# Gated attention layer with top-k key index, pooling branch and output

A Trainium2 kernel in Tile, and a series of changes to it. Each change is traced through the code, then its result is given.

The kernel projects the normalised input, selects keys per query block with a small indexer while it computes a pooling branch, and then runs attention and the output projection. In `phase_attention` each block of 128 queries forms two units, and `flat` lists every pair of unit and key tile `kt` up to the unit's own block. One step issues, in code order, `ahead` (loads and transposes), `reach` (row maxima on TensorE and VectorE), `flip` (mask transposes), the deferred calls in `pend`, then `logits`, and `values` two steps behind. TensorE writes the PSUM tags `st`, `ps` and `pv`; ScalarE and VectorE empty them, and GpSimd adds the exponentials into `ACC`. Row sums go through `sums`, `inverse` and `close`, and the semaphores are derived from the tiles each instruction touches, while `tc.manual_schedule()` keeps the written order.

## The inputs

The reference program's inputs, by name, type and shape:

~~~text
x: float32 [1, 4096, 1024]
positions: int32 [1, 4096]
norm_g: float32 [1, 1024]
w_in: float32 [1, 1024, 4648]
merge_bias: float32 [1, 2, 1024]
q_norm_g: float32 [1, 64]
k_norm_g: float32 [1, 64]
pool_w: float32 [1, 4, 128, 128]
pool_scale: float32 [1, 512]
w_branch_a: float32 [1, 512, 1024]
w_branch_b: float32 [1, 512, 1024]
w_out: float32 [1, 1024, 1024]
~~~

## The kernel

This version passes the check below. Parts that the changes do not touch are left out, as marked.

~~~python
import math
from contextlib import ExitStack
from statistics import NormalDist
import numpy as np
import concourse.bass as bass
import concourse.tile as tile
from concourse import mybir
F32 = mybir.dt.float32
F32R = mybir.dt.float32r
BF = mybir.dt.bfloat16
I32 = mybir.dt.int32
U8 = mybir.dt.uint8
AF = mybir.ActivationFunctionType
OP = mybir.AluOpType
AX = mybir.AxisListType
PSUM = bass.MemoryType.PSUM
DRAM = bass.MemoryType.DRAM
S, D, P = 4096, 1024, 128
NB = S // P
KT = D // P
CH = 512
NCH = S // CH
EPS = 1e-6
C_Q, C_K, C_V, C_QI, C_KI, C_WI = 0, 512, 640, 768, 1024, 1056
C_ZA, C_U, C_ZB, C_GA, C_GB = 1064, 1576, 2088, 2600, 3624
NROW = 1064
INV_FREQ = [1.0, 0.1939227432012558, 0.03760603070259094, 0.007292664609849453,
# ... lines 28 to 30 left out
TWO_PI = (6.28125, 0.0019350051879882812, 3.019813448190689e-07, 1.0253376606378076e-11)
MAGIC = 12582912.0
LAG = 2
SB = 3
TB = 6
FL = 4
FB = 0
FD = 4
FE = 2
AL = 4
AP = 6
AD = 10
SPD = 1
QB = 3
BB = 2
BTL = 5
EV = 2048
PB = 1
SGB = 4
SGN = 1
WR = 2
WWAIT = 5
RL = 4
RLAG = 1
CHN = 4.0
SLK = 0.3
BKE = 2.0
BKA = 1.5
BKD = 3.0
PSS = 0.2
AHEAD = 0.03
def bc(ap, shape):
    return ap.to_broadcast(shape)
class K:
    def __init__(self, tc, a):
        self.tc, self.nc, self.a = tc, tc.nc, a
        self.es = ExitStack()
        self.cp = self.es.enter_context(tc.tile_pool(name="consts", reuse_waits="tile", bufs=1))
        self.dp = self.es.enter_context(tc.tile_pool(name="scratch", bufs=1, space=DRAM))
    def consts(self):
        nc, cp, a = self.nc, self.cp, self.a
        self.esi = ExitStack()
        ci = self.ci = self.esi.enter_context(self.tc.tile_pool(name="constsi", reuse_waits="tile", bufs=1))
        self.flag = cp.tile([P, NB], F32, name="flag")
        self.es1 = ExitStack()
        c1 = self.es1.enter_context(self.tc.tile_pool(name="consts1", reuse_waits="tile", bufs=1))
        ii = c1.tile([P, P], I32, name="ii")
        nc.gpsimd.iota(ii, pattern=[[1, P]], base=0, channel_multiplier=-1)
        self.ident = cp.tile([P, P], F32, name="ident")
        nc.vector.tensor_scalar(self.ident, ii, 0.0, None, op0=OP.is_equal)
        self.kis = ci.tile([P, S], F32R, name="kis")
        self.wi = ci.tile([P, NB, 8], F32, name="wi")
        self.qn2 = ci.tile([P, NB, 9], F32, name="qn2")
        self.cst = cp.tile([P, a["cst"].shape[1]], F32, name="cst")
        self.trig = c1.tile([P, NB, 24], F32, name="trig")
        self.col = cp.tile([P, 28], F32, name="col")
        self.gqk = c1.tile([P, 10, 64], F32, name="gqk")
    def tables(self, pt):
        nc, a = self.nc, self.a
        with self.tc.tile_pool(name="prep", reuse_waits="tile", bufs=1) as sp:
            rows = sp.tile([28, P], F32, name="rows")
# ... lines 92 to 94 left out
            pos_i = sp.tile([NB, P], I32, name="pos_i")
            nc.sync.dma_start(pos_i, a["positions"].rearrange("o (t p) -> (o t) p", p=P))
            gq = sp.tile([P, 2, 64], F32, name="gq")
# ... lines 98 to 104 left out
            pos_f = sp.tile([NB, P], F32, name="pos_f")
# ... lines 106 to 109 left out
            pos = sp.tile([P, NB], F32, name="pos")
            nc.vector.tensor_copy(pos, pt[:, 32:64])
            sh = [P, NB, 12]
            ang = sp.tile(sh, F32, name="ang")
            nc.vector.tensor_tensor(ang, bc(pos[:, :, None], sh), bc(self.cst[:, None, 0:12], sh), op=OP.mult)
            n = sp.tile(sh, F32, name="n")
            nc.vector.tensor_scalar(n, ang, 1.0 / (2 * math.pi), MAGIC, op0=OP.mult, op1=OP.add)
            nc.vector.tensor_scalar(n, n, -MAGIC, None, op0=OP.add)
            nh = sp.tile(sh, F32, name="nh")
            nc.vector.tensor_scalar(nh, n, 1.0 / 2048, MAGIC, op0=OP.mult, op1=OP.add)
            nc.vector.tensor_scalar(nh, nh, -MAGIC, 2048.0, op0=OP.add, op1=OP.mult)
            nl = sp.tile(sh, F32, name="nl")
# ... lines 122 to 126 left out
            r2 = sp.tile([P, NB, 24], F32, name="r2")
            nc.vector.tensor_copy(r2[:, :, 12:24], ang)
            nc.vector.tensor_scalar(r2[:, :, 0:12], ang, math.pi / 2, None, op0=OP.add)
            w = sp.tile([P, NB, 24], F32, name="w")
# ... lines 131 to 136 left out
    def rsqrt(self, pool, v, shape):
        nc = self.nc
        y = pool.tile(shape, F32, name="rsq_y")
        t = pool.tile(shape, F32, name="rsq_t")
        nc.scalar.activation(t, v, AF.Sqrt)
        nc.vector.reciprocal(y, t)
        nc.gpsimd.tensor_tensor(t, y, y, op=OP.mult)
        nc.gpsimd.tensor_tensor(t, t, v, op=OP.mult)
        nc.gpsimd.tensor_scalar(t, t, -0.5, 1.5, op0=OP.mult, op1=OP.add)
        nc.gpsimd.tensor_tensor(v, y, t, op=OP.mult)
    def mm3(self, out, lh, ll, rh, rl, kt):
        nc = self.nc
        for k in range(kt):
            nc.tensor.matmul(out, lh(k), rh(k), start=(k == 0), stop=False)
            nc.tensor.matmul(out, lh(k), rl(k), start=False, stop=False)
            nc.tensor.matmul(out, ll(k), rh(k), start=False, stop=(k == kt - 1))
    def phase1(self):
        nc, tc, a = self.nc, self.tc, self.a
        self.rowD = self.dp.tile([S, NROW], F32, name="rowD")
        self.hD = [self.dp.tile([NB, P, KT, P], F32, name=f"hD{i}") for i in range(2)]
        w_in = a["w_in"][0]
        xf = a["x"][0]
        with ExitStack() as es:
            sp = es.enter_context(tc.tile_pool(name="p1", reuse_waits="tile", bufs=2))
            esx = ExitStack()
            xp = esx.enter_context(tc.tile_pool(name="p1x", reuse_waits="tile", bufs=2, side="right"))
            wp = es.enter_context(tc.tile_pool(name="p1w", reuse_waits="tile", bufs=1))
            pp = es.enter_context(tc.tile_pool(name="p1ps", reuse_waits="tile", bufs=2, space=PSUM))
            X, H, M, R, W = {}, {}, {}, {}, {}
            gn = xp.tile([P, D], F32, name="gn", bufs=1)
            def ep():
                esx.close()
                self.esr = ExitStack()
                self.early = self.esr.enter_context(tc.tile_pool(name="a2e", reuse_waits="tile", bufs=2, side="right"))
                self.on_early(0)
            def load_x(t):
                X[t] = xp.tile([P, D], F32, name="x", bufs=5)
                nc.sync.dma_start(X[t], xf[t * P:(t + 1) * P])
            def stats(t):
                rs = sp.tile([P, 1], F32, name="rs", bufs=3)
                sq = xp.tile([P, D], BF, name="sq")
                nc.scalar.activation(sq, X[t], AF.Square, accum_out=rs)
                nc.vector.tensor_scalar(rs, rs, 1.0 / D, EPS, op0=OP.mult, op1=OP.add)
                self.rsqrt(sp, rs, [P, 1])
                nc.vector.scalar_tensor_tensor(X[t], X[t], rs, gn, op0=OP.mult, op1=OP.mult)
            def transp(t, f):
                if f == 0:
                    H[t] = (sp.tile([P, KT, P], F32R, name="hh", bufs=3), sp.tile([P, KT, P], F32R, name="hl", bufs=3))
                h, l = H[t]
                pt = pp.tile([P, 4, P], F32, name="pt")
# ... lines 187 to 195 left out
            def project(t, key, c0=0, c1=None):
                if t not in M:
                    M[t] = (pp.tile([P, 1024], F32, name="ma"), pp.tile([P, 512], F32, name="mb"))
                hh, hl = H[t]
                wh, wl = W[key]
                c1 = c1 or wh.shape[2]
                m, o = {"q": (M[t][0], 0), "kv": (M[t][0], 512), "i": (M[t][1], 0)}[key]
                self.mm3(m[:, o + c0:o + c1], lambda k: hh[:, k], lambda k: hl[:, k], lambda k: wh[:, k, c0:c1],
                         lambda k: wl[:, k, c0:c1], KT)
            def evac(t):
                ma, mb = M.pop(t)
                r = sp.tile([P, NROW], F32, name="row", bufs=3)
                qk = ma[:, 0:640].rearrange("p (h d) -> p h d", d=64)
                sq = sp.tile([P, 10, 64], F32, name="sqk")
                nc.scalar.activation(sq, qk, AF.Square)
                ss = sp.tile([P, 10], F32, name="ss")
# ... lines 212 to 220 left out
                for v, h, half, o in ((rq, 10, 8, 0), (ri, 9, 4, 8)):
                    sh = [P, h, 2, half]
                    x12 = v[:, :, 0:2 * half].rearrange("p h (s e) -> p h s e", s=2)
                    mc = sp.tile(sh, F32, name=f"mc{half}")
                    ms = sp.tile(sh, F32, name=f"ms{half}")
# ... lines 226 to 233 left out
            def index_key(t):
                r = R.pop(t)
                si = sp.tile([P, 9, 32], F32, name="si")
# ... lines 237 to 239 left out
                k4 = sp.tile([P, 4, 32], F32, name="k4")
                nc.gpsimd.tensor_copy(k4, bc(r[:, None, C_KI:C_KI + 32], [P, 4, 32]))
                pk = pp.tile([P, 4, P], F32, name="pt")
# ... lines 243 to 248 left out
            def weights(key, c0, w):
                hi = wp.tile([P, KT, w], F32R, name=f"w{key}h")
                lo = wp.tile([P, KT, w], F32R, name=f"w{key}l")
                W[key] = (hi, lo)
                todo = []
                for o in range(0, w, 128):
                    e = min(w, o + 128)
                    raw = xp.tile([P, KT, 128], F32, name="wraw", bufs=WR)
                    nc.sync.dma_start(raw[:, :, :e - o], w_in[:, c0 + o:c0 + e].rearrange("(k p) c -> p k c", p=P))
                    todo.append((slice(o, e), raw[:, :, :e - o]))
                def part():
                    q, r = todo.pop(0)
                    nc.scalar.activation(hi[:, :, q], r, AF.Copy)
                    nc.vector.tensor_tensor(lo[:, :, q], r, hi[:, :, q].bitcast(F32), op=OP.subtract)
                return part
            load_x(0)
            grow = xp.tile([1, D], F32, name="grow", bufs=1)
            nc.sync.dma_start(grow, a["norm_g"])
            one = xp.tile([1, P], F32, name="one", bufs=1)
# ... lines 268 to 274 left out
            pg = pp.tile([P, 1024], F32, name="ma")
# ... lines 276 to 303 left out
            self.tables(pp.tile([P, 512], F32, name="pt"))
# ... lines 305 to 331 left out
    def on_early(self, part):
        nc, a = self.nc, self.a
        if part == 0:
            self.first_w = []
            self.first_h = self.load_h(self.early, 0, 2 * P, 1)
        for c0 in ((C_U, C_ZB), (C_GA, C_GA + P), (C_GA + 2 * P,))[part]:
            raw = self.early.tile([P, KT, P], F32, name="wraw", bufs=2)
            nc.sync.dma_start(raw, a["w_in"][0, :, c0:c0 + P].rearrange("(k p) c -> p k c", p=P))
            self.first_w.append(self.split(self.early, raw, [P, KT, P], "wg", bufs=5))
    def load_h(self, pool, c, w, bufs):
        r = w // P
        out = []
        for i in range(2):
            t = pool.tile([P, r, KT, P], F32R, name=f"h{i}", bufs=bufs)
            self.nc.sync.dma_start(t.bitcast(F32), self.hD[i][c * r:(c + 1) * r].rearrange("t p k n -> p t k n"))
            out.append(t)
        return out
    def split(self, pool, src, shape, name, bufs=2):
        nc = self.nc
        h = pool.tile(shape, F32R, name=name + "h", bufs=bufs)
        l = pool.tile(shape, F32R, name=name + "l", bufs=bufs)
        nc.scalar.activation(h, src, AF.Copy)
        nc.vector.tensor_tensor(l, src, h.bitcast(F32), op=OP.subtract)
        return h, l
    def guess(self, room, pc):
        nc = self.nc
        used = 0
        def take(*sh):
            nonlocal used
            n = math.prod(sh)
            t = room[:, used:used + n]
            used += n
            return t if len(sh) == 1 else t.rearrange("p (a b) -> p a b", b=sh[1])
        self.T0 = self.ci.tile([P, NB], F32, name="T0")
        self.SL = self.ci.tile([P, NB], F32, name="SL")
# ... lines 367 to 404 left out
    def phase_index(self):
        nc, tc, a = self.nc, self.tc, self.a
        v = nc.vector
        self.biasD = self.dp.tile([NB, P, S], BF, name="biasD")
        self.gD = self.dp.tile([20, P, S], F32, name="gD")
        self.bD = [self.dp.tile([4, P, S], F32, name=f"bD{i}") for i in range(2)]
        w_in = a["w_in"][0]
        es = ExitStack()
        sp = es.enter_context(tc.tile_pool(name="a2", reuse_waits="tile", bufs=2))
        rp = es.enter_context(tc.tile_pool(name="a2r", reuse_waits="tile", bufs=1))
        pp = es.enter_context(tc.tile_pool(name="a2ps", reuse_waits="tile", bufs=2, space=PSUM))
        es.enter_context(tc.manual_schedule())
        v.memset(self.flag, 0.0)
        RING = 9984
        ring = rp.tile([P, RING], F32, name="ring")
# ... lines 420 to 430 left out
        pend = []
        def later(n, f, *args):
            pend.append((now + n, f, args))
        def due():
            for x in [x for x in pend if x[0] <= now]:
                pend.remove(x)
                x[1](*x[2])
        clk = {"pe": 0.0, "act": 0.0, "dve": 0.0, "pool": 0.0}
        def use(eng, cost, dep=0.0):
            clk[eng] = max(clk[eng], dep) + cost
            return clk[eng]
        Q = {}
        def prep(b):
            q = sp.tile([P, 256], F32, name="qi")
            nc.sync.dma_start(q, self.rowD[b * P:(b + 1) * P, C_QI:C_QI + 256])
            t = sp.tile([P, 8, P], F32R, name="qT")
            yield
            q4 = [sp.tile([P, 4, 4, 32], F32, name="q4", bufs=2) for _ in range(2)]
            for f in range(2):
                nc.gpsimd.tensor_copy(q4[f], bc(q[:, f * P:(f + 1) * P].rearrange("p (h d) -> p h d", d=32)
                                                [:, :, None, :], [P, 4, 4, 32]))
                use("pool", 1.1)
            yield
            yield
            for f in range(2):
                yield
                pt = pp.tile([P, 4, P], F32, name="pt", bufs=1)
                for h in range(4):
                    nc.tensor.transpose(pt[:, h], q4[f][:, h].rearrange("p r d -> p (r d)"), self.ident)
                tp = use("pe", 0.44)
                yield
                sl = t[:, f * 4:f * 4 + 4]
                use("dve", 0.6, use("act", 0.48, tp) + 0.2)
                nc.scalar.activation(sl, pt, AF.Copy)
                v.tensor_tensor(sl[64:], pt[64:], sl[64:].bitcast(F32), op=OP.subtract)
            Q[b] = t
        def scores(b):
            L = P * (b + 1)
# ... lines 469 to 471 left out
            def piece(o, h):
                n = min(1024, L - o)
                ps = pp.tile([P, 1024], F32, name="ps")
# ... lines 475 to 480 left out
                def relu():
                    rl = sp.tile([P, 1024], F32, name="rl", bufs=RL)
                    nc.scalar.activation(rl[:, :n], ps[:, :n], AF.Relu)
                    ps_free[me] = t = use("act", 0.05 + n * 0.834e-3, max(tp + 0.2, rl_free[-RL]))
                    rl_free.append(t + 2.0)
                    later(1, add, rl, len(rl_free) - 1, t)
                def add(rl, k, t):
                    nonlocal last
                    rl_free[k] = use("dve", 0.13 + n * 1.04e-3, t + 0.2)
                    v.scalar_tensor_tensor(acc[:, o:o + n], rl[:, :n], self.wi[:, b, h:h + 1], acc[:, o:o + n],
                                           op0=OP.mult, op1=OP.add)
                    last -= 1
                    if last == 0:
                        v.memset(acc[0:64, L - 64:L], -3e38)
                        ready.add(b)
# ... lines 496 to 515 left out
        def evals(g):
            return sum(-(-P * (b + 1) // EV) for b in g)
        def topk(g):
# ... lines 519 to 521 left out
            T = sp.tile([P, 8], F32, name="tk_t")[:, :n]
            A = sp.tile([P, 2, 8], F32, name="tk_a")[:, :, :n]
            B = sp.tile([P, 2, 8], F32, name="tk_b")[:, :, :n]
            cur = sp.tile([P, 2, 8], F32, name="tk_c")[:, :, :n]
            dd = sp.tile([P, 2, 8], F32, name="tk_d")[:, :, :n]
            n_e = max(-(-P * (b + 1) // EV) for b in g)
            s4 = sp.tile([P, 4, 8], F32, name="tk_s")
            ss = s4[:, 0, :n]
            r1 = sp.tile([P, 8], F32, name="tk_r")[:, :n]
            r2 = sp.tile([P, 8], F32, name="tk_q")[:, :n]
            x1 = sp.tile([P, 8], F32, name="tk_x")[:, :n]
            x2 = sp.tile([P, 8], F32, name="tk_y")[:, :n]
            it = sp.tile([P, 8], F32, name="tk_i")[:, :n]
            mk = sp.tile([P, 6, 8], I32, name="tk_m")
            nd, hi, lo, s1, s2 = (mk[:, i, :n] for i in range(5))
            z0 = sp.tile([P, 8], F32, name="tk_z")[:, :n]
# ... lines 538 to 547 left out
            for i in range(7):
                SG = {}
                for j, b in enumerate(g):
                    L = P * (b + 1)
                    sg = SG[b] = sp.tile([P, S], mybir.dt.float8e4, name="sg", bufs=SGN)
# ... lines 553 to 603 left out
        def finish(b, j, sg, T, ss):
            L = P * (b + 1)
            acc = where[b]
            n_p = -(-L // 1024)
            v9 = sp.tile([P, 9], F32, name="v9")
            cand = sp.tile([P, 32], F32, name="cand")
            v.tensor_copy(v9[:, 0:1], T[:, j:j + 1])
            for p in range(n_p):
                o = p * 1024
                n = min(1024, L - o)
                z = sp.tile([P, 1024], F32, name="rl", bufs=RL)
# ... lines 615 to 620 left out
            sel = sp.tile([P, 4], F32, name="sel")
            j9 = sp.tile([P, 9], F32, name="j9")
# ... lines 623 to 627 left out
            for p in range(n_p):
                o = p * 1024
                n = min(1024, L - o)
                bt = sp.tile([P, 1024], BF, name="bt", bufs=2)
# ... lines 632 to 642 left out
        mraw = sp.tile([P, 4, P], F32, name="sgm", bufs=SGB)
        nc.sync.dma_start(mraw, a["pool_w"][0].rearrange("g p c -> p g c"))
        for g in range(4):
            wm.append(self.split(rp, mraw[:, g], [P, P], f"wm{g}", bufs=1))
            hl = rp.tile([P, 16], F32, name=f"halo{g}")
            nc.gpsimd.memset(hl, 0.0)
            halo.append(hl)
        def pool(c, g, pu, pz):
            win = 2 << g
            u = sp.tile([P, 16 + w2], F32, name="u", bufs=PB)
            nc.gpsimd.tensor_copy(u[:, 0:16], halo[g])
            nc.scalar.activation(u[:, 16:], pu, AF.Copy)
            sg = sp.tile([P, w2], F32, name="sgm", bufs=SGB)
            nc.scalar.activation(sg, pz, AF.Sigmoid)
            use("act", 0.26 + 0.36)
            def sums():
                nc.gpsimd.tensor_copy(halo[g], u[:, w2:])
                use("pool", 0.2 + 0.62 * (g + 1))
                cur, lo, sh = u, 0, 1
                for i in range(g + 1):
                    nx = sp.tile([P, 16 + w2], F32, name=f"s{i % 2}", bufs=PB)
                    nc.gpsimd.tensor_tensor(nx[:, lo + sh:], cur[:, lo + sh:], cur[:, lo:16 + w2 - sh], op=OP.add)
                    cur, lo, sh = nx, lo + sh, sh * 2
                if c == 0:
                    nc.gpsimd.tensor_tensor(cur[:, 16:32], cur[:, 16:32], self.cst[:, 32 + 16 * g:48 + 16 * g],
                                            op=OP.mult)
                zs = sp.tile([P, w2], F32, name="zsm", bufs=3)
                v.tensor_tensor(zs, pz, sg, op=OP.mult)
                use("dve", 0.4)
                later(2, mean, cur, zs)
            def mean(cur, zs):
                p = cur[:, 16:]
                v.scalar_tensor_tensor(p, p, 1.0 / win, u[:, 16:], op0=OP.mult, op1=OP.subtract)
                use("dve", 0.4)
                later(1, hi, p, zs)
            def hi(p, zs):
                ph = sp.tile([P, w2], F32R, name="ph", bufs=2)
                nc.scalar.activation(ph, p, AF.Copy)
                use("act", 0.31)
                later(1, lo_, p, ph, zs)
            def lo_(p, ph, zs):
                pl = sp.tile([P, w2], F32R, name="pl", bufs=2)
                nc.gpsimd.tensor_tensor(pl, p, ph.bitcast(F32), op=OP.subtract)
                use("pool", 0.6)
                later(2, mix, ph, pl, zs)
            def mix(ph, pl, zs):
                pm = pp.tile([P, w2], F32, name="pd", bufs=3)
                self.mm3(pm, lambda k: wm[g][0], lambda k: wm[g][1], lambda k: ph, lambda k: pl, 1)
                use("pe", 0.33)
                later(1, scale, pm, zs)
            def scale(pm, zs):
                v.scalar_tensor_tensor(zs, pm, self.col[:, 24 + g:25 + g], zs, op0=OP.mult, op1=OP.mult)
                use("dve", 0.4)
                later(1, bhi, zs)
            def bhi(zs):
                bh = sp.tile([P, w2], F32R, name="bh", bufs=PB)
                nc.scalar.activation(bh, zs, AF.Copy)
                use("act", 0.31)
                later(1, blo, zs, bh)
            def blo(zs, bh):
                bl = sp.tile([P, w2], F32R, name="bl", bufs=PB)
                nc.gpsimd.tensor_tensor(bl, zs, bh.bitcast(F32), op=OP.subtract)
                use("pool", 0.6)
                for i, t in enumerate((bh, bl)):
                    nc.sync.dma_start(self.bD[i][g, :, c * w2:(c + 1) * w2], t.bitcast(F32))
            later(1, sums)
        def gate(c, kind, i, pd):
            sg = sp.tile([P, w2], F32, name="sgm", bufs=SGB)
            use("act", 0.36)
            if kind == "za":
                nc.scalar.activation(sg, pd, AF.Sigmoid)
                def silu():
                    zs = sp.tile([P, w2], F32, name="zsm", bufs=3)
                    v.tensor_tensor(zs, pd, sg, op=OP.mult)
                    nc.sync.dma_start(self.gD[16 + i, :, c * w2:(c + 1) * w2], zs)
# ... lines 718 to 722 left out
        W, H = {}, {}
        raws = {}
        def fetch(s, m):
            raw = raws[s, m] = self.early.tile([P, KT, P], F32, name="wraw", bufs=2)
# ... lines 727 to 737 left out
        def weight(s, m):
            def parts():
                raw = raws.pop((s, m))
                hi = self.early.tile([P, KT, P], F32R, name="wgh", bufs=5)
                lo = self.early.tile([P, KT, P], F32R, name="wgl", bufs=5)
                nc.scalar.activation(hi, raw, AF.Copy)
                use("act", 0.95)
                W[s, m] = (hi, lo)
                later(1, rest, raw, hi, lo)
            def rest(raw, hi, lo):
                nc.gpsimd.tensor_tensor(lo, raw, hi.bitcast(F32), op=OP.subtract)
                use("pool", 2.3)
                if m + 2 < len(sweeps[s]):
                    fetch(s, m + 2)
            later(1 if m < 2 else WWAIT, parts)
        def due_all():
            nonlocal now
            while pend:
                due()
                now += 1
        def load_b(pool, c):
            out = []
            for i in range(2):
                t = pool.tile([P, 4, CH], F32R, name=f"h{i}", bufs=1)
                nc.sync.dma_start(t.bitcast(F32), self.bD[i][:, :, c * CH:(c + 1) * CH].rearrange("k p n -> p k n"))
                out.append(t)
            return out
        def chunk(s, c):
            nonlocal turn
            turn += 1
            pool = sp if turn % 2 else self.early
            H[s, c] = load_b(pool, c) if sweeps[s][0][0] == "y" else self.load_h(pool, c, w2, 1)
        turn = 0
        def project_b(s):
            G = []
            todo = [self.gD[8 + m, :, c * CH:(c + 1) * CH] for c in range(S // CH) for m in range(8)]
            for c in range(S // CH):
# ... lines 775 to 777 left out
                for m in range(8):
                    while len(G) < 3 and todo:
                        d = todo.pop(0)
                        G.append((d, sp.tile([P, CH], F32, name="sgm", bufs=SGB)))
                        nc.sync.dma_start(G[-1][1], d)
                    dst, gb = G.pop(0)
                    pd = pp.tile([P, CH], F32, name="pd", bufs=3)
# ... lines 785 to 791 left out
                    def out(gb=gb, pd=pd, dst=dst):
                        use("dve", 0.67)
                        v.tensor_tensor(gb, pd, gb, op=OP.mult)
                        nc.sync.dma_start(dst, gb)
                    later(1, out)
                    yield
        def dense():
            for s, mine in enumerate(sweeps):
# ... lines 800 to 803 left out
                for c in range(S // w2):
# ... lines 805 to 810 left out
                    for m, (kind, i) in enumerate(mine):
                        pd = pp.tile([P, w2], F32, name="pd", bufs=3)
# ... lines 813 to 831 left out
        def slot(i):
            g = groups[i] if i < len(groups) else []
            q = groups[i - 1] if i > 0 else []
            L = sum(P * (b + 1) for b in g)
            n = sum(8 * -(-P * (b + 1) // 1024) for b in g)
            l = sum(P * (b + 1) for b in q)
            ve = n * 0.15 + L * 8 * 1.04e-3 + l * 3.2e-3 + (18 if q else 0) + 2 * len(q)
            sc = n * 0.05 + L * 8 * 0.834e-3 + 7 * (l * 0.834e-3 + 0.28 * evals(q)) + 1.0 * len(g)
            ch = 7 * (l * 0.834e-3 + 0.28 * evals(q) + CHN) + l * 2.2e-3 if q else 0
            return max(ve, sc, ch)
# ... lines 842 to 854 left out
        self.guess(ring[:, RING - 1200:], pp.tile([P, w2], F32, name="pd", bufs=3)[:, 0:1])
# ... lines 856 to 914 left out
    def phase_exact(self):
        nc, tc, a = self.nc, self.tc, self.a
        with ExitStack() as es:
            sp = es.enter_context(tc.tile_pool(name="x", reuse_waits="tile", bufs=1))
            pp = es.enter_context(tc.tile_pool(name="xps", reuse_waits="tile", bufs=1, space=PSUM))
            one = sp.tile([P, 1], F32, name="one")
            nc.vector.memset(one, 1.0)
            pc = pp.tile([1, NB], F32, name="pc")
            nc.tensor.matmul(pc, one, self.flag, start=True, stop=True)
            cnt = sp.tile([1, NB + 1], I32, name="cnt")
            tot = sp.tile([1, 1], F32, name="tot")
# ... lines 926 to 934 left out
    def exact_block(self, b):
        nc, tc, a = self.nc, self.tc, self.a
        v = nc.vector
        with ExitStack() as es:
            sp = es.enter_context(tc.tile_pool(name="xb", reuse_waits="tile", bufs=1))
            pp = es.enter_context(tc.tile_pool(name="xbps", reuse_waits="tile", bufs=1, space=PSUM))
            row = self.rowD.rearrange("(t p) c -> t p c", p=P)[bass.ds(b, 1)].rearrange("t p c -> (t p) c")
            q = sp.tile([P, NROW - C_QI], F32, name="q")
            nc.sync.dma_start(q, row[:, C_QI:NROW])
            lim = sp.tile([P, 1], F32, name="lim")
            nc.sync.dma_start(lim, a["cst"][:, 96 + 7 * NB:96 + 8 * NB][:, bass.ds(b, 1)])
            q4 = sp.tile([P, 8, 4, 32], F32, name="q4")
            nc.gpsimd.tensor_copy(q4, bc(q[:, 0:256].rearrange("p (h d) -> p h d", d=32)[:, :, None, :], [P, 8, 4, 32]))
            t = sp.tile([P, 8, P], F32R, name="t")
            for f in range(2):
                pt = pp.tile([P, 4, P], F32, name="pt")
# ... lines 951 to 955 left out
            acc = sp.tile([P, S], F32, name="acc")
            work = sp.tile([P, S], F32, name="work")
            for p in range(4):
                o = p * 1024
                key = sp.tile([P, 1024], F32, name="key")
# ... lines 961 to 963 left out
                sm = sp.tile([P, 1024], F32, name="sm")
                for h in range(8):
                    ps = pp.tile([P, 1024], F32, name="ps", bufs=2)
                    for s in range(0, 1024, 512):
                        nc.tensor.matmul(ps[:, s:s + 512], t[:, h], self.kis[:, o + s:o + s + 512], start=True,
                                         stop=True)
                    rl = sp.tile([P, 1024], F32, name="rl", bufs=2)
                    nc.scalar.activation(rl, ps, AF.Relu)
                    w = q[:, C_WI - C_QI + h:C_WI - C_QI + h + 1]
                    if h == 0:
                        v.tensor_scalar(sm, rl, w, None, op0=OP.mult)
                    else:
                        v.scalar_tensor_tensor(sm, rl, w, sm, op0=OP.mult, op1=OP.add)
                v.tensor_tensor(acc[:, o:o + 1024], acc[:, o:o + 1024], sm, op=OP.add)
            v.tensor_copy(work, acc)
            m8 = sp.tile([P, 8], F32, name="m8")
            for _ in range(32):
                v.max(m8, work)
                v.match_replace(out=work, in_to_replace=m8, in_values=work, imm_value=-3.3e38)
            v.tensor_tensor(work, work, acc, op=OP.is_equal)
            bt = sp.tile([P, S], BF, name="bt")
            v.tensor_scalar(bt, work, -1e30, None, op0=OP.mult)
            nc.sync.dma_start(self.biasD[bass.ds(b, 1)].rearrange("t p c -> (t p) c"), bt)
    def phase_attention(self):
        nc, tc, a = self.nc, self.tc, self.a
        self.oD = self.dp.tile([4, P, S], F32, name="oD")
        es = ExitStack()
        sp = es.enter_context(tc.tile_pool(name="b", reuse_waits="tile", bufs=2))
        rp = es.enter_context(tc.tile_pool(name="br", reuse_waits="tile", bufs=1))
        pp = es.enter_context(tc.tile_pool(name="bps", reuse_waits="tile", bufs=1, space=PSUM))
        es.enter_context(tc.manual_schedule())
        v, act, pe = nc.vector, nc.scalar, nc.tensor
        ks = rp.tile([P, 2, S], F32R, name="ks")
        k2 = rp.tile([P, 2, S], F32R, name="k2")
        vv = rp.tile([P, NB, 128], F32, name="vv")
        id4 = rp.tile([P, 4, P], BF, name="id4")
        v.tensor_copy(id4, bc(self.ident[:, None, :], [P, 4, P]))
        ones = rp.tile([P, 64], F32, name="ones")
        v.memset(ones, 1.0)
        sel = self.cst[:, 96 + 8 * NB:96 + 8 * NB + 4]
        units = [(b, half) for b in range(NB) for half in range(2)]
        flat = [(u, kt) for u, (b, _) in enumerate(units) for kt in range(b + 1)]
        L_, Q, BI, BT, MX, T, ACC, PV = {}, {}, {}, {}, {}, {}, {}, {}
        pend = []
        step = 0
        def st():
            return pp.tile([P, 4, P], F32, name="st", bufs=SB)
        def later(n, f, *args):
            pend.append((step + n, f, args))
        def due():
            for x in [x for x in pend if x[0] <= step]:
                pend.remove(x)
                x[1](*x[2])
        def load(b):
            rows = slice(b * P, (b + 1) * P)
            L = P * (b + 1)
            qk = sp.tile([P, 640], F32, name="qk")
            nc.sync.dma_start(qk, self.rowD[rows, 0:640])
            nc.sync.dma_start(vv[:, b], self.rowD[rows, C_V:C_V + 128])
            bt = sp.tile([P, S], BF, name="bias", bufs=BB)
            if b < 2:
                nc.gpsimd.memset(bt[:, :L], 0.0)
                nc.gpsimd.memset(bt[0:64, L - 64:L], -1e30)
            else:
                nc.sync.dma_start(bt[:, :L], self.biasD[b, :, :L])
            BI[b] = bt
            q2 = sp.tile([P, 10, 2, 64], F32, name="q2", bufs=1)
            nc.gpsimd.tensor_copy(q2, bc(qk.rearrange("p (h d) -> p h d", d=64)[:, :, None, :], [P, 10, 2, 64]))
            L_[b] = q2
        def prep(b):
            rows = slice(b * P, (b + 1) * P)
            q2 = L_.pop(b)
            pt = st()
            for g in range(2):
                pe.transpose(pt[:, g], q2[:, 8 + g].rearrange("p r d -> p (r d)"), self.ident)
            kt = ks[:, :, rows]
            act.activation(kt, pt[:, 0:2], AF.Copy)
            act.activation(k2[0:64, :, rows], pt[0:64, 0:2], AF.Copy)
            act.activation(k2[64:68, :, rows], bc(sel[64:68, 0:2][:, :, None], [4, 2, P]), AF.Copy)
            v.tensor_tensor(kt[64:], pt[64:, 0:2], kt[64:].bitcast(F32), op=OP.subtract)
            qh = sp.tile([P, 8, P], F32R, name="qh", bufs=QB)
            ql = sp.tile([P, 8, P], F32R, name="ql", bufs=QB)
            Q[b] = (qh, ql)
            for f in range(2):
                pt = st()
                for h in range(4):
                    pe.transpose(pt[:, h], q2[:, f * 4 + h].rearrange("p r d -> p (r d)"), self.ident)
                sl = slice(f * 4, f * 4 + 4)
                act.activation(qh[:, sl], pt, AF.Copy)
                v.tensor_tensor(ql[0:64, sl], pt[0:64], qh[0:64, sl].bitcast(F32), op=OP.subtract)
        def flip(b, k0):
            if k0 == 0:
                BT[b] = sp.tile([P, NB, P], BF, name="bT")
            n = min(FL, b + 1 - k0)
            pt = st().rearrange("p j q -> p (j q)").bitcast(BF).rearrange("p (k q) -> p k q", q=P)
            for i in range(n):
                pe.transpose(pt[:, i], BI[b][:, (k0 + i) * P:(k0 + i + 1) * P], id4[:, 0])
            act.activation(BT[b][:, k0:k0 + n], pt[:, 0:n], AF.Copy)
        def maxima(u):
            b, half = units[u]
            L = P * (b + 1)
            qh = Q[b][0]
            mf = sp.tile([P, 4], F32, name="mf", bufs=8)
            n_c = -(-L // 1024)
            for j in range(4):
                h = 2 * half + j % 2 + 4 * (j // 2)
                mx = sp.tile([P, 4], F32, name="mx", bufs=4)
                for c in range(n_c):
                    o = c * 1024
                    n = min(1024, L - o)
                    ps = pp.tile([P, 1024], F32, name="ps", bufs=2)
                    for s in range(0, n, 512):
                        e = min(n, s + 512)
                        pe.matmul(ps[:, s:e], qh[:, h], ks[:, j // 2, o + s:o + e], start=True, stop=True)
                    jk = sp.tile([P, 1024], BF, name="jk")
                    v.tensor_tensor_reduce(out=jk[:, :n], in0=ps[:, :n], in1=BI[b][:, o:o + n], scale=1.0,
                                           scalar=-3e38 if c == 0 else mx[:, c - 1:c], op0=OP.add, op1=OP.max,
                                           accum_out=mf[:, j:j + 1] if c == n_c - 1 else mx[:, c:c + 1])
                    yield (j * L + o + n) / (4 * L)
            MX[u] = mf
        def spread(u):
            b, half = units[u]
            pm = st()
            pe.matmul(pm[64:68, 0], MX.pop(u), self.ident, start=True, stop=True)
            ql = Q[b][1].rearrange("p (g h) q -> p g h q", g=2)
            for i in range(2):
                act.activation(ql[64:68, :, 2 * half + i], bc(pm[64:68, 0:1], [4, 2, P]), AF.Copy,
                               scale=sel[64:68, 2 + i:3 + i])
        def logits(u, kt):
            b, half = units[u]
            qh, ql = Q[b]
            o = slice(kt * P, (kt + 1) * P)
            s = st()
            on = (kt + 1) * FB // 16 > kt * FB // 16
            for g in range(2):
                hs = slice(4 * g + 2 * half, 4 * g + 2 * half + 2)
                out = s[:, 2 * g:2 * g + 2]
                pe.matmul(out, ks[:, g, o], qh[:, hs], start=True, stop=False)
                pe.matmul(out, k2[0:68, g, o], ql[0:68, hs], start=False, stop=not on)
            mask = bc(BT[b][:, kt:kt + 1], [P, 4, P])
            if kt % 2 == 0:
                T[u, kt // 2] = sp.tile([P, 2, 4, P], F32, name="tt", bufs=TB)
            t = T[u, kt // 2][:, kt % 2]
            if on:
                pe.matmul(s, id4[:, 0], mask, start=False, stop=True)
                act.activation(t, s, AF.Exp)
            else:
                v.tensor_tensor(t, s, mask, op=OP.add)
                act.activation(t, t, AF.Exp)
            p = kt // 2
            if kt % 2 == 1 and p > 0:
                if p == 1:
                    ACC[u] = sp.tile([P, 2, 4, P], F32, name="acc")
                first = T[u, 0] if p == 1 else ACC[u]
                nc.gpsimd.tensor_tensor(ACC[u], first, T[u, p], op=OP.add)
        def values(u, kt):
            b, half = units[u]
            if kt == 0:
                PV[u] = pp.tile([P, 2, P], F32, name="pv")
            pv = PV[u]
            t = T[u, kt // 2][:, kt % 2]
            for g in range(2):
                pe.matmul(pv[64 * g:64 * g + 64], vv[:, kt, 64 * g:64 * g + 64], t[:, 2 * g:2 * g + 2],
                          start=(kt == 0), stop=(kt == b))
            if kt == b:
                ov = sp.tile([P, 2, P], F32, name="ov", bufs=8)
                act.activation(ov, pv, AF.Copy)
                del PV[u]
                later(FD if b > 2 else 1, sums, u, ov)
        def sums(u, ov):
            b, half = units[u]
            n = b + 1
            parts = []
            if n >= 4:
                parts += [ACC[u][:, 0], ACC[u][:, 1]]
            elif n >= 2:
                parts += [T[u, 0][:, 0], T[u, 0][:, 1]]
            if n % 2:
                parts.append(T[u, n // 2][:, 0])
            ps = st()
            for i, x in enumerate(parts):
                for g in range(2):
                    pe.matmul(ps[64 * g:64 * g + 64, 0:2], ones, x[:, 2 * g:2 * g + 2], start=(i == 0),
                              stop=(i == len(parts) - 1))
            sm = sp.tile([P, 2, P], F32, name="sm")
            act.activation(sm, ps[:, 0:2], AF.Copy)
            for p in range((n + 1) // 2):
                del T[u, p]
            ACC.pop(u, None)
            later(FE, inverse, u, ov, sm)
        def inverse(u, ov, sm):
            pt = st()
            for i in range(2):
                pe.transpose(pt[:, i], sm[:, i], self.ident)
            rl = sp.tile([P, 2, 2], F32, name="rl")
            v.reciprocal(rl, pt[:, 0:2].rearrange("p i (g d) -> p i g d", g=2)[:, :, :, 0])
            r4 = sp.tile([P, 2, 2, 64], F32, name="r4")
            act.activation(r4, bc(rl[:, :, :, None], [P, 2, 2, 64]), AF.Copy)
            later(FE, close, u, ov, r4)
        def close(u, ov, r4):
            b, half = units[u]
            pt = st()
            for i in range(2):
                pe.transpose(pt[:, i], r4[:, i].rearrange("p g d -> p (g d)"), self.ident)
            v.tensor_tensor(ov, pt[:, 0:2], ov, op=OP.mult)
            for i in range(2):
                nc.sync.dma_start(self.oD[2 * half + i, :, b * P:(b + 1) * P], ov[:, i])
        flips = [(sum(2 * (x + 1) for x in range(b)) + k0, b, k0) for b in range(NB) for k0 in range(0, b + 1, FL)]
        state = {"u": -1, "f": 1.0, "gen": None, "load": 0, "prep": 0, "flip": []}
        def loaded(b):
            while state["load"] <= min(b, NB - 1):
                x = state["load"] - BB
                if x >= 0 and (flips and flips[0][1] <= x or state["u"] + state["f"] < 2 * x + 2):
                    break
                load(state["load"])
                state["load"] += 1
        def ahead(i):
            now = units[flat[max(i, 0)][0]][0]
            u = flat[min(i + AL + AP, len(flat) - 1)][0]
            b = min(units[min(u + 1, len(units) - 1)][0], now + QB - 1)
            loaded(b)
            while state["prep"] <= b and state["prep"] < state["load"]:
                prep(state["prep"])
                state["prep"] += 1
            u = flat[min(i + AL + AP + AD, len(flat) - 1)][0]
            loaded(min(units[min(u + 1, len(units) - 1)][0], state["prep"]))
        def reach(i):
            if i >= len(flat):
                goal = len(units)
            else:
                u, kt = flat[i]
                goal = u + 1 + (kt + 1) / (units[u][0] + 1)
            while state["u"] + state["f"] < goal - 1e-9 and not (state["u"] == len(units) - 1 and state["f"] >= 1):
                if state["f"] >= 1:
                    state["u"] += 1
                    state["f"] = 0.0
                    state["gen"] = maxima(state["u"])
                state["f"] = next(state["gen"])
                if state["f"] >= 1:
                    next(state["gen"], None)
                    later(SPD, spread, state["u"])
        n = len(flat)
        for step in range(-AL, n + LAG + FD + 2 * FE + 1):
            if step < n:
                ahead(step)
                reach(step + AL)
            while flips and flips[0][0] <= step + BTL:
                flip(*flips.pop(0)[1:])
            due()
            if 0 <= step < n:
                logits(*flat[step])
            if 0 <= step - LAG < n:
                values(*flat[step - LAG])
        es.close()
    def phase_out(self):
        nc, tc, a = self.nc, self.tc, self.a
        es = ExitStack()
        sp = es.enter_context(tc.tile_pool(name="c", reuse_waits="tile", bufs=2))
        wp = es.enter_context(tc.tile_pool(name="cw", reuse_waits="tile", bufs=1))
        pp = es.enter_context(tc.tile_pool(name="cps", reuse_waits="tile", bufs=2, space=PSUM))
        v = nc.vector
        w2 = 2 * P
        A, Y = {}, {}
        def load(c):
            cs = slice(c * w2, (c + 1) * w2)
            A[c] = []
            for kk in range(4):
                o = sp.tile([P, w2], F32, name="o", bufs=3)
                nc.sync.dma_start(o, self.oD[kk, :, cs])
                z = sp.tile([P, w2], F32, name="z", bufs=3)
                nc.sync.dma_start(z, self.gD[16 + kk, :, cs])
                v.tensor_tensor(o, o, z, op=OP.mult)
                A[c].append(self.split(sp, o, [P, w2], "a", bufs=8))
        wa_h = wp.tile([P, 4, D], F32R, name="wah")
        wa_l = wp.tile([P, 4, D], F32R, name="wal")
        wo_h = wp.tile([P, KT, D], F32R, name="woh")
        wo_l = wp.tile([P, KT, D], F32R, name="wol")
        def put(h, l, k, rows):
            raw = sp.tile([P, D], F32, name="raw", bufs=4)
            for p0, r0, n, src in rows:
                nc.sync.dma_start(raw[p0:p0 + n], src[r0:r0 + n])
            nc.scalar.activation(h[:, k], raw, AF.Copy)
            v.tensor_tensor(l[:, k], raw, h[:, k].bitcast(F32), op=OP.subtract)
        def branch(c):
            cs = slice(c * w2, (c + 1) * w2)
            Y[c] = []
            for m in range(8):
                ga = sp.tile([P, w2], F32, name="ga", bufs=3)
                nc.sync.dma_start(ga, self.gD[m, :, cs])
                yb = sp.tile([P, w2], F32, name="yb", bufs=3)
                nc.sync.dma_start(yb, self.gD[8 + m, :, cs])
                ms = slice(m * P, (m + 1) * P)
                pa = pp.tile([P, w2], F32, name="pa", bufs=4)
# ... lines 1257 to 1262 left out
        def project(c):
            for t in range(2):
                rows = slice(c * w2 + t * P, c * w2 + (t + 1) * P)
                for f in range(2):
                    fs = slice(f * 512, f * 512 + 512)
                    x = sp.tile([P, 512], F32, name="x", bufs=3)
                    nc.sync.dma_start(x, a["x"][0, rows, fs])
                    po = pp.tile([P, 512], F32, name="po")
# ... lines 1271 to 1317 left out
NAMES = ("x", "positions", "norm_g", "w_in", "merge_bias", "q_norm_g", "k_norm_g", "pool_w", "pool_scale",
         "w_branch_a", "w_branch_b", "w_out")
def kernel(x, positions, norm_g, w_in, merge_bias, q_norm_g, k_norm_g, pool_w, pool_scale,
# ... lines 1321 to 1328 left out
    a = {n: nc.dram_tensor(n, v.shape, mybir.dt.from_np(v.dtype), kind="ExternalInput").ap()
         for n, v in arrays.items()}
    a["out"] = nc.dram_tensor("out", x.shape, F32, kind="ExternalOutput").ap()
# ... lines 1332 to 1342 left out
~~~

## The check

Each version is built for the chip and then run in the instruction-level simulator with its race detector on. The run must end, and the outputs must be finite and agree with the reference within bounds. A version can fail by a data race (a PSUM bank conflict among them), a semaphore race, a deadlock, NaN or inf, wrong values, a read of memory that it has not written, or a refusal by the build. The simulator fills memory that was never written with NaN and refuses most reads of bytes that still belong to an earlier tile. Tile gives a tile its slot at its first write; tiles of one tag take their slots in the order in which the code first writes them, while other ready work may be reordered; a deadlock over slots is found when the kernel is built.

## Change 1, to the kernel above

~~~diff
--- before.py
+++ after.py
@@ -41,8 +41,8 @@
 AP = 6
 AD = 10
 SPD = 1
-QB = 3
-BB = 2
+QB = 4
+BB = 3
 BTL = 5
 EV = 2048
 PB = 1
@@ -1063,7 +1063,7 @@
             b, half = units[u]
             L = P * (b + 1)
             qh = Q[b][0]
-            mf = sp.tile([P, 4], F32, name="mf", bufs=8)
+            mf = sp.tile([P, 4], F32, name="mf", bufs=4)
             n_c = -(-L // 1024)
             for j in range(4):
                 h = 2 * half + j % 2 + 4 * (j // 2)
@@ -1126,10 +1126,10 @@
                 pe.matmul(pv[64 * g:64 * g + 64], vv[:, kt, 64 * g:64 * g + 64], t[:, 2 * g:2 * g + 2],
                           start=(kt == 0), stop=(kt == b))
             if kt == b:
-                ov = sp.tile([P, 2, P], F32, name="ov", bufs=8)
+                ov = sp.tile([P, 2, P], F32, name="ov")
                 act.activation(ov, pv, AF.Copy)
                 del PV[u]
-                later(FD if b > 2 else 1, sums, u, ov)
+                later(FD, sums, u, ov)
         def sums(u, ov):
             b, half = units[u]
             n = b + 1
~~~

The change raises `QB` to 4 and `BB` to 3, cuts `mf` to four buffers and `ov` to the pool's two, and runs `sums` after `FD` steps for every block. Two things are to be checked: whether the six `tt` slots cover every `T` tile still awaiting `sums`, and whether each third `ov` is first written only after code that closes the one two units earlier.

A `tt` slot is taken at each even `kt`: steps 0, 1, 2, 4, 6, 8, then 9, 11, 12, 14, 16, 18, 20, 22. With `later(FD, sums, u, ov)`, units 0 to 5 run `sums` at steps 6, 7, 9, 11, 14 and 17. Each of the seventh to fourteenth tiles follows the `sums` of the tile six places earlier, and blocks above 2 already used `FD`. Six slots suffice.

Units 0, 1 and 2 write `ov` at steps 2, 3 and 5, and pool `b` gives two slots. `close` of unit 0 falls at 2 + 4 + 2 + 2 = step 10. At step 5 `act.activation(ov, pv, AF.Copy)` of unit 2 therefore waits, and ScalarE, a strict FIFO by the Trainium skill's PSUM page, stops there.

At step 6 `ahead` calls `prep(4)`. Its three `pt` tiles fill the three `st` slots, and their ScalarE copies stand behind the stalled `ov`. `sums` of unit 0, also at step 6, needs a fourth `st`. Without it `inverse` and `close` of unit 0 never run, so unit 0 keeps its `ov`. The circle is closed.

Verdict: it deadlocks.

Result: the version deadlocked.

~~~text
DeadlockException: Deadlock detected!
Tile ov_30455 (needed by I-30456, InstActivation from kernel.py::1130) is waiting for a slot of tag 'ov' (without tag= or offset=, a tile's tag is its name) of pool 'b' (bufs=2); all of that tag's slots are held by ov_30396, ov_30413.
Tile st_30492 (needed by I-30493, InstMatmult from kernel.py::1146) is waiting for a slot of tag 'st' (without tag= or offset=, a tile's tag is its name) of pool 'bps' (bufs=3); all of that tag's slots are held by st_30457, st_30466, st_30473.
If the tiles on a line above must be live at the same time, raise bufs= for their tag or give some of them another tag.
  line 1332, in kernel: with tile.TileContext(nc) as tc:
~~~

## Change 2, to the kernel above

This one passes the check and is taken as given; some later changes start from it.

~~~diff
--- before.py
+++ after.py
@@ -1094,6 +1094,7 @@
             qh, ql = Q[b]
             o = slice(kt * P, (kt + 1) * P)
             s = st()
+            mask = BT[b][:, kt:kt + 1]
             on = (kt + 1) * FB // 16 > kt * FB // 16
             for g in range(2):
                 hs = slice(4 * g + 2 * half, 4 * g + 2 * half + 2)
@@ -1105,10 +1106,9 @@
                 T[u, kt // 2] = sp.tile([P, 2, 4, P], F32, name="tt", bufs=TB)
             t = T[u, kt // 2][:, kt % 2]
             if on:
-                pe.matmul(s, id4[:, 0], mask, start=False, stop=True)
                 act.activation(t, s, AF.Exp)
             else:
-                v.tensor_tensor(t, s, mask, op=OP.add)
+                v.tensor_tensor(t, s, bc(mask, [P, 4, P]), op=OP.add)
                 act.activation(t, t, AF.Exp)
             p = kt // 2
             if kt % 2 == 1 and p > 0:
~~~

## Change 3, on top of change 2

~~~diff
--- before.py
+++ after.py
@@ -1156,7 +1156,12 @@
             for i in range(2):
                 pe.transpose(pt[:, i], sm[:, i], self.ident)
             rl = sp.tile([P, 2, 2], F32, name="rl")
-            v.reciprocal(rl, pt[:, 0:2].rearrange("p i (g d) -> p i g d", g=2)[:, :, :, 0])
+            x = pt[:, 0:2].rearrange("p i (r g d) -> p i r g d", r=2, g=2)[:, :, :, :, 0]
+            if units[u][0]:
+                v.tensor_reduce(out=rl, in_=x.rearrange("p i r g -> p i g r"), op=OP.add, axis=AX.X)
+                v.reciprocal(rl, rl)
+            else:
+                v.reciprocal(rl, x[:, :, 0])
             r4 = sp.tile([P, 2, 2, 64], F32, name="r4")
             act.activation(r4, bc(rl[:, :, :, None], [P, 2, 2, 64]), AF.Copy)
             later(FE, close, u, ov, r4)
~~~

The change makes `inverse` read the transposed sums as two halves of two 32-wide groups, adding the halves before the reciprocal except in block 0. Two things are to be checked: whether the rows that `sums` writes into `ps` follow the order half, group, 32 copies that `x` assumes, and whether `tensor_reduce` along `AX.X` reduces the `r` axis into the `[P, 2, 2]` tile `rl`.

`sums` issues `pe.matmul(ps[64 * g:64 * g + 64, 0:2], ones, x[:, 2 * g:2 * g + 2], start=(i == 0),` with `ones` 64 wide, and accumulates all `parts` into the same rows. Rows 0 to 63 each hold the whole sum S0 of head group 0, and rows 64 to 127 the whole sum S1 of group 1. After the transposes these rows are columns of `pt`. The view with `r=2, g=2` takes element (r, g) from column 64r + 32g: columns 0 and 32 hold S0, columns 64 and 96 hold S1. The axis named `r` thus runs over head groups, and `g` over copies of one sum.

The permuted view `p i g r` ends in `r`, so `axis=AX.X` adds its two elements and leaves `[P, 2, 2]`, the shape of `rl`. The reduction does what it is asked, but what it adds is S0 + S1, for both groups.

From block 1 on, `close` scales both groups by 1 / (S0 + S1). In block 0 `x[:, :, 0]` gives S0 to both groups. Every access is to written memory; the attention output simply has the wrong denominators.

Verdict: it gives wrong values.

Result: the version gave wrong values.

~~~text
output 0 (1, 4096, 1024): relative error 3.693e-01 (under 2e-2 is asked for); farthest at (0, 1553, 70): 54.500118255615234 for 99.04792022705078
~~~

## Change 4, on top of change 2

~~~diff
--- before.py
+++ after.py
@@ -998,7 +998,7 @@
         vv = rp.tile([P, NB, 128], F32, name="vv")
         id4 = rp.tile([P, 4, P], BF, name="id4")
         v.tensor_copy(id4, bc(self.ident[:, None, :], [P, 4, P]))
-        ones = rp.tile([P, 64], F32, name="ones")
+        ones = rp.tile([P, 32], F32, name="ones")
         v.memset(ones, 1.0)
         sel = self.cst[:, 96 + 8 * NB:96 + 8 * NB + 4]
         units = [(b, half) for b in range(NB) for half in range(2)]
@@ -1101,7 +1101,8 @@
                 out = s[:, 2 * g:2 * g + 2]
                 pe.matmul(out, ks[:, g, o], qh[:, hs], start=True, stop=False)
                 pe.matmul(out, k2[0:68, g, o], ql[0:68, hs], start=False, stop=not on)
-            mask = bc(BT[b][:, kt:kt + 1], [P, 4, P])
+                if on:
+                    pe.matmul(out, id4[:, 0], bc(mask, [P, 2, P]), start=False, stop=True)
             if kt % 2 == 0:
                 T[u, kt // 2] = sp.tile([P, 2, 4, P], F32, name="tt", bufs=TB)
             t = T[u, kt // 2][:, kt % 2]
@@ -1116,6 +1117,12 @@
                     ACC[u] = sp.tile([P, 2, 4, P], F32, name="acc")
                 first = T[u, 0] if p == 1 else ACC[u]
                 nc.gpsimd.tensor_tensor(ACC[u], first, T[u, p], op=OP.add)
+            elif kt == b and kt >= 2:
+                if p == 1:
+                    ACC[u] = sp.tile([P, 2, 4, P], F32, name="acc")
+                    nc.gpsimd.tensor_copy(ACC[u][:, 1], T[u, 0][:, 1])
+                first = T[u, 0] if p == 1 else ACC[u]
+                nc.gpsimd.tensor_tensor(ACC[u][:, 0], first[:, 0], t, op=OP.add)
         def values(u, kt):
             b, half = units[u]
             if kt == 0:
@@ -1132,31 +1139,28 @@
                 later(FD if b > 2 else 1, sums, u, ov)
         def sums(u, ov):
             b, half = units[u]
-            n = b + 1
-            parts = []
-            if n >= 4:
-                parts += [ACC[u][:, 0], ACC[u][:, 1]]
-            elif n >= 2:
-                parts += [T[u, 0][:, 0], T[u, 0][:, 1]]
-            if n % 2:
-                parts.append(T[u, n // 2][:, 0])
+            x = ACC.pop(u) if b >= 2 else T[u, 0]
             ps = st()
-            for i, x in enumerate(parts):
+            for r in range(2 if b else 1):
                 for g in range(2):
-                    pe.matmul(ps[64 * g:64 * g + 64, 0:2], ones, x[:, 2 * g:2 * g + 2], start=(i == 0),
-                              stop=(i == len(parts) - 1))
+                    o = 64 * r + 32 * g
+                    pe.matmul(ps[o:o + 32, 0:2], ones, x[:, r, 2 * g:2 * g + 2], start=True, stop=True)
             sm = sp.tile([P, 2, P], F32, name="sm")
             act.activation(sm, ps[:, 0:2], AF.Copy)
-            for p in range((n + 1) // 2):
+            for p in range(b // 2 + 1):
                 del T[u, p]
-            ACC.pop(u, None)
             later(FE, inverse, u, ov, sm)
         def inverse(u, ov, sm):
             pt = st()
             for i in range(2):
                 pe.transpose(pt[:, i], sm[:, i], self.ident)
             rl = sp.tile([P, 2, 2], F32, name="rl")
-            v.reciprocal(rl, pt[:, 0:2].rearrange("p i (g d) -> p i g d", g=2)[:, :, :, 0])
+            x = pt[:, 0:2].rearrange("p i (r g d) -> p i r g d", r=2, g=2)[:, :, :, :, 0]
+            if units[u][0]:
+                v.tensor_reduce(out=rl, in_=x.rearrange("p i r g -> p i g r"), op=OP.add, axis=AX.X)
+                v.reciprocal(rl, rl)
+            else:
+                v.reciprocal(rl, x[:, :, 0])
             r4 = sp.tile([P, 2, 2, 64], F32, name="r4")
             act.activation(r4, bc(rl[:, :, :, None], [P, 2, 2, 64]), AF.Copy)
             later(FE, close, u, ov, r4)
@@ -1213,7 +1217,10 @@
             if 0 <= step < n:
                 logits(*flat[step])
             if 0 <= step - LAG < n:
-                values(*flat[step - LAG])
+                u, kt = flat[step - LAG]
+                if kt % 2 or kt == units[u][0]:
+                    for k in range(kt - kt % 2, kt + 1):
+                        values(u, k)
         es.close()
     def phase_out(self):
         nc, tc, a = self.nc, self.tc, self.a
~~~

The change folds an odd last tile into `ACC`, keeps the two halves' sums apart in 32-row groups until `inverse` adds them, and issues `values` in pairs. Two things are to be checked: whether `ACC[u]` holds every key tile exactly once when `sums` pops it, and whether every row of `ps[:, 0:2]` copied into `sm` has been written for each block, block 0 included.

For b = 2 the new branch copies `T[u, 0][:, 1]` into half 1 of `ACC[u]` and adds `T[u, 0][:, 0]` and the last tile into half 0. For larger b each odd `kt` from 3 on adds a pair, the first on top of `T[u, 0]`, and an even last `kt` adds `t` to half 0. An odd b ends on an odd `kt` and skips the `elif`. Blocks 0 and 1 use `T[u, 0]`. Every key tile is held once.

With `o = 64 * r + 32 * g` and two values each of `r` and `g`, matmuls of 32 rows start at 0, 32, 64 and 96 and cover 128 rows. For block 0, `range(2 if b else 1)` gives only r = 0, so rows 0 to 63 alone are written. `act.activation(sm, ps[:, 0:2], AF.Copy)` reads all 128.

The three `st` slots have long been in use: `prep(0)` and `prep(1)` alone pass six tiles through them. Rows 64 to 127 still belong to an earlier `st` tile, and the simulator refuses the read in unit 0's `sums` at step 3. As arithmetic, finite leftovers there would not matter: `self.ident` meets those rows with zeros in columns 0 and 32, the only ones block 0 uses.

Verdict: it reads memory that it has not written, or goes out of bounds.

Result: the version read memory that it had not written, or went out of bounds.

~~~text
RuntimeError: Attempt to read data for psum tensor st_30396 (id: 1506) accessed memory that's potentially conflicting with
  - st_30340 (line 1010, 
~~~

## Change 5, to the kernel above

~~~diff
--- before.py
+++ after.py
@@ -1168,25 +1168,22 @@
             v.tensor_tensor(ov, pt[:, 0:2], ov, op=OP.mult)
             for i in range(2):
                 nc.sync.dma_start(self.oD[2 * half + i, :, b * P:(b + 1) * P], ov[:, i])
-        flips = [(sum(2 * (x + 1) for x in range(b)) + k0, b, k0) for b in range(NB) for k0 in range(0, b + 1, FL)]
         state = {"u": -1, "f": 1.0, "gen": None, "load": 0, "prep": 0, "flip": []}
-        def loaded(b):
-            while state["load"] <= min(b, NB - 1):
-                x = state["load"] - BB
-                if x >= 0 and (flips and flips[0][1] <= x or state["u"] + state["f"] < 2 * x + 2):
-                    break
+        def ahead(i):
+            j = min(i + AL + AP, len(flat) - 1)
+            u, kt = flat[j]
+            for b in range(state["prep"], min(NB, units[min(u + 1, len(units) - 1)][0] + 1)):
+                while state["load"] <= b:
+                    load(state["load"])
+                    state["load"] += 1
+                prep(b)
+                state["prep"] += 1
+            j = min(i + AL + AP + AD, len(flat) - 1)
+            u, kt = flat[j]
+            nb = units[min(u + 1, len(units) - 1)][0]
+            while state["load"] <= min(nb, state["prep"]):
                 load(state["load"])
                 state["load"] += 1
-        def ahead(i):
-            now = units[flat[max(i, 0)][0]][0]
-            u = flat[min(i + AL + AP, len(flat) - 1)][0]
-            b = min(units[min(u + 1, len(units) - 1)][0], now + QB - 1)
-            loaded(b)
-            while state["prep"] <= b and state["prep"] < state["load"]:
-                prep(state["prep"])
-                state["prep"] += 1
-            u = flat[min(i + AL + AP + AD, len(flat) - 1)][0]
-            loaded(min(units[min(u + 1, len(units) - 1)][0], state["prep"]))
         def reach(i):
             if i >= len(flat):
                 goal = len(units)
@@ -1202,6 +1199,7 @@
                 if state["f"] >= 1:
                     next(state["gen"], None)
                     later(SPD, spread, state["u"])
+        flips = [(sum(2 * (x + 1) for x in range(b)) + k0, b, k0) for b in range(NB) for k0 in range(0, b + 1, FL)]
         n = len(flat)
         for step in range(-AL, n + LAG + FD + 2 * FE + 1):
             if step < n:
~~~

The change removes `loaded`, lets `ahead` call `load` and `prep` by lookahead alone without the `BB` and `QB` limits, and moves the `flips` list down. Two things are to be checked: whether every `flip` and `maxima` read of `BI[b - 2]` can finish before `load(b)` needs its `bias` slot, and whether the three `qh` and `ql` slots cover all blocks prepared but still in use.

At step -4 the lookahead reaches unit 5, so `ahead` runs `load` and `prep` for blocks 0, 1 and 2, then `load(3)`. Block 2's `bias` waits for `maxima(0)`, `maxima(1)` and `flip(0, 0)`. These need nothing queued behind it, so it gets its slot. Block 3's `bias` waits for the readers of `BI[1]`: `flip(1, 0)`, `maxima(2)` and `maxima(3)`.

Blocks 0 to 2 fill the three `qh` slots, and block 0's is read by the logits of steps 0 and 1. At step -1 the lookahead reaches block 3 and `prep(3)` is issued. Its `act.activation(qh[:, sl], pt, AF.Copy)` waits for those logits, and VectorE's subtraction into `ql` waits for that `qh`. VectorE is a strict FIFO and matmuls run in program order, as the Trainium skill's PSUM page states.

Behind the subtraction stand the last two reduces of `maxima(3)`, holding both `ps` slots and `BI[1]`. At step 0 `maxima(4)` needs a third `ps`, and on TensorE its matmul precedes the logits. Logits wait for `ps`, `ps` for VectorE, VectorE for `qh`, and `qh` for the logits. Block 3's `bias` waits with them.

Verdict: it deadlocks.

Result: the version deadlocked.

~~~text
DeadlockException: Deadlock detected!
Tile bias_30184 (needed by I-30185, InstDMACopy from kernel.py::1028) is waiting for a slot of tag 'bias' (without tag= or offset=, a tile's tag is its name) of pool 'b' (bufs=2); all of that tag's slots are held by bias_30123, bias_30154.
Tile qh_30290 (needed by I-30297, InstActivation from kernel.py::1052) is waiting for a slot of tag 'qh' (without tag= or offset=, a tile's tag is its name) of pool 'b' (bufs=3); all of that tag's slots are held by qh_30104, qh_30135, qh_30165.
Tile ps_30325 (needed by I-30326, InstMatmult from kernel.py::1077) is waiting for a slot of tag 'ps' (without tag= or offset=, a tile's tag is its name) of pool 'bps' (bufs=2); all of that tag's slots are held by ps_30314, ps_30319.
[cut]
~~~

## Change 6, on top of change 2

This one passes the check and is taken as given; a later change starts from it.

~~~diff
--- before.py
+++ after.py
@@ -1101,7 +1101,8 @@
                 out = s[:, 2 * g:2 * g + 2]
                 pe.matmul(out, ks[:, g, o], qh[:, hs], start=True, stop=False)
                 pe.matmul(out, k2[0:68, g, o], ql[0:68, hs], start=False, stop=not on)
-            mask = bc(BT[b][:, kt:kt + 1], [P, 4, P])
+                if on:
+                    pe.matmul(out, id4[:, 0], bc(mask, [P, 2, P]), start=False, stop=True)
             if kt % 2 == 0:
                 T[u, kt // 2] = sp.tile([P, 2, 4, P], F32, name="tt", bufs=TB)
             t = T[u, kt // 2][:, kt % 2]
~~~

## Change 7, on top of change 2

~~~diff
--- before.py
+++ after.py
@@ -1094,7 +1094,6 @@
             qh, ql = Q[b]
             o = slice(kt * P, (kt + 1) * P)
             s = st()
-            mask = BT[b][:, kt:kt + 1]
             on = (kt + 1) * FB // 16 > kt * FB // 16
             for g in range(2):
                 hs = slice(4 * g + 2 * half, 4 * g + 2 * half + 2)
@@ -1116,6 +1115,12 @@
                     ACC[u] = sp.tile([P, 2, 4, P], F32, name="acc")
                 first = T[u, 0] if p == 1 else ACC[u]
                 nc.gpsimd.tensor_tensor(ACC[u], first, T[u, p], op=OP.add)
+            elif kt == b and kt >= 2:
+                if p == 1:
+                    ACC[u] = sp.tile([P, 2, 4, P], F32, name="acc")
+                    nc.gpsimd.tensor_copy(ACC[u][:, 1], T[u, 0][:, 1])
+                first = T[u, 0] if p == 1 else ACC[u]
+                nc.gpsimd.tensor_tensor(ACC[u][:, 0], first[:, 0], t, op=OP.add)
         def values(u, kt):
             b, half = units[u]
             if kt == 0:
~~~

The change removes the early `mask` binding from `logits` and adds a branch that folds an odd last tile into the first half of `ACC[u]`. Two things are to be checked: whether `mask` is still bound to the right slice of `BT[b]` before the vector add, and whether the `parts` that `sums` builds count each key tile exactly once for every `n`.

`mask = bc(BT[b][:, kt:kt + 1], [P, 4, P])` still stands between the matmuls and the add, and nothing reads `mask` above it. It selects the same `kt`, and the later `bc(mask, [P, 4, P])` asks for the shape `mask` already has. The mask is right.

Take block 4, so n = 5. At `kt` 3, `ACC[u]` becomes `T[u, 0]` plus `T[u, 1]`. At `kt` 4 the new branch adds `t`, which is `T[u, 2][:, 0]`, into `ACC[u][:, 0]`. `sums` then takes both halves of `ACC[u]` because n >= 4. Since n is odd it also runs `parts.append(T[u, n // 2][:, 0])`, the same `T[u, 2][:, 0]` again. Tiles 0 to 3 count once and tile 4 twice.

For n = 3 the parts come from `T` alone and `ACC` is popped unread, so each tile counts once. An even n never enters the `elif`. Every odd n from 5 to 31, fourteen blocks beginning with rows 512 to 639, divides by a sum that holds the diagonal tile twice, while `values` adds that tile to `pv` once. Those rows come out wrongly scaled.

Verdict: it gives wrong values.

Result: the version gave wrong values.

~~~text
output 0 (1, 4096, 1024): relative error 6.001e-02 (under 2e-2 is asked for); farthest at (0, 623, 690): 6.282773971557617 for 27.223400115966797
~~~

## Change 8, on top of change 6

~~~diff
--- before.py
+++ after.py
@@ -998,7 +998,7 @@
         vv = rp.tile([P, NB, 128], F32, name="vv")
         id4 = rp.tile([P, 4, P], BF, name="id4")
         v.tensor_copy(id4, bc(self.ident[:, None, :], [P, 4, P]))
-        ones = rp.tile([P, 64], F32, name="ones")
+        ones = rp.tile([P, 32], F32, name="ones")
         v.memset(ones, 1.0)
         sel = self.cst[:, 96 + 8 * NB:96 + 8 * NB + 4]
         units = [(b, half) for b in range(NB) for half in range(2)]
@@ -1117,6 +1117,12 @@
                     ACC[u] = sp.tile([P, 2, 4, P], F32, name="acc")
                 first = T[u, 0] if p == 1 else ACC[u]
                 nc.gpsimd.tensor_tensor(ACC[u], first, T[u, p], op=OP.add)
+            elif kt == b and kt >= 2:
+                if p == 1:
+                    ACC[u] = sp.tile([P, 2, 4, P], F32, name="acc")
+                    nc.gpsimd.tensor_copy(ACC[u][:, 1], T[u, 0][:, 1])
+                first = T[u, 0] if p == 1 else ACC[u]
+                nc.gpsimd.tensor_tensor(ACC[u][:, 0], first[:, 0], t, op=OP.add)
         def values(u, kt):
             b, half = units[u]
             if kt == 0:
@@ -1133,31 +1139,28 @@
                 later(FD if b > 2 else 1, sums, u, ov)
         def sums(u, ov):
             b, half = units[u]
-            n = b + 1
-            parts = []
-            if n >= 4:
-                parts += [ACC[u][:, 0], ACC[u][:, 1]]
-            elif n >= 2:
-                parts += [T[u, 0][:, 0], T[u, 0][:, 1]]
-            if n % 2:
-                parts.append(T[u, n // 2][:, 0])
+            x = ACC.pop(u) if b >= 2 else T[u, 0]
             ps = st()
-            for i, x in enumerate(parts):
+            for r in range(2):
                 for g in range(2):
-                    pe.matmul(ps[64 * g:64 * g + 64, 0:2], ones, x[:, 2 * g:2 * g + 2], start=(i == 0),
-                              stop=(i == len(parts) - 1))
+                    o = 64 * r + 32 * g
+                    pe.matmul(ps[o:o + 32, 0:2], ones, x[:, min(r, b), 2 * g:2 * g + 2], start=True, stop=True)
             sm = sp.tile([P, 2, P], F32, name="sm")
             act.activation(sm, ps[:, 0:2], AF.Copy)
-            for p in range((n + 1) // 2):
+            for p in range(b // 2 + 1):
                 del T[u, p]
-            ACC.pop(u, None)
             later(FE, inverse, u, ov, sm)
         def inverse(u, ov, sm):
             pt = st()
             for i in range(2):
                 pe.transpose(pt[:, i], sm[:, i], self.ident)
             rl = sp.tile([P, 2, 2], F32, name="rl")
-            v.reciprocal(rl, pt[:, 0:2].rearrange("p i (g d) -> p i g d", g=2)[:, :, :, 0])
+            x = pt[:, 0:2].rearrange("p i (r g d) -> p i r g d", r=2, g=2)[:, :, :, :, 0]
+            if units[u][0]:
+                v.tensor_reduce(out=rl, in_=x.rearrange("p i r g -> p i g r"), op=OP.add, axis=AX.X)
+                v.reciprocal(rl, rl)
+            else:
+                v.reciprocal(rl, x[:, :, 0])
             r4 = sp.tile([P, 2, 2, 64], F32, name="r4")
             act.activation(r4, bc(rl[:, :, :, None], [P, 2, 2, 64]), AF.Copy)
             later(FE, close, u, ov, r4)
@@ -1214,7 +1217,10 @@
             if 0 <= step < n:
                 logits(*flat[step])
             if 0 <= step - LAG < n:
-                values(*flat[step - LAG])
+                u, kt = flat[step - LAG]
+                if kt % 2 or kt == units[u][0]:
+                    for k in range(kt - kt % 2, kt + 1):
+                        values(u, k)
         es.close()
     def phase_out(self):
         nc, tc, a = self.nc, self.tc, self.a
~~~

The change folds an odd last tile into `ACC`, has `sums` write four 32-row groups that `inverse` combines, and issues `values` in pairs. Two things are to be checked: whether block 0, with `min(r, b)`, fills all of `ps[:, 0:2]` and has its sum counted once by `inverse`, and whether paired `values` calls visit each `kt` once, in order, within the six `tt` slots.

In block 0 `min(r, b)` is 0 for both `r`, so all four matmuls read `T[u, 0][:, 0]`, the only half written. `o` takes 0, 32, 64 and 96 and `ones` is 32 wide, so all 128 rows of `ps[:, 0:2]` are written before the copy into `sm`. `x[:, :, 0]` then takes columns 0 and 32, groups 0 and 1 of r = 0, which counts the sum once. In block 1 the halves are key tiles 0 and 1. From block 2 on `ACC[u]` holds even tiles in half 0, an even last one included, and odd tiles in half 1. The reduction along `r` adds the two halves.

An odd `kt` issues `kt - 1` and `kt`, an even last `kt` issues itself, and an even `kt` below b waits one step. Each is visited once, ascending, so `start=(kt == 0)` comes first and `stop=(kt == b)` last.

A `tt` tile written at step s is last read by `values` within three steps, or in blocks 0 and 1 by `sums` within four. Tiles start on distinct steps, so the sixth successor comes at s + 6 or later. Six slots suffice. The two `acc` slots suffice too: block 2, which now uses them, first writes them at steps 8 and 11, its `sums` read them at steps 11 and 14, and the third `acc` is first written at step 15.

Verdict: it passes the check.

Result: the version passed the check.
